# A change to a kernel

A Trainium2 kernel in Tile for eight cores. Each change is traced through the code before it is run; then its result is given, and at the end why.

## The inputs

From the reference program:

~~~python
D_MODEL = 1024
BATCH = 1
SEQ = 512
DEPTH = 2
N_MIXERS = 2
N_GLA_LAYERS = (DEPTH + 1) // 2
N_SWA_LAYERS = DEPTH // 2
GLA_HEADS = 4
GLA_DK = D_MODEL // 2
GLA_DV = D_MODEL
GLA_HK = GLA_DK // GLA_HEADS
GLA_HV = GLA_DV // GLA_HEADS
GLA_GATE_RANK = 16
GLA_GATE_NORMALIZER = 16.0
GLA_CHUNK = 64
GLA_IN = 2 * GLA_DK + 2 * GLA_DV + GLA_GATE_RANK
SWA_HEAD_DIM = 64
SWA_Q_HEADS = D_MODEL // SWA_HEAD_DIM
SWA_GROUP = 8
SWA_KV_HEADS = SWA_Q_HEADS // SWA_GROUP
SWA_WINDOW = 128
SWA_BLOCK = SWA_WINDOW
SWA_IN = (SWA_Q_HEADS + 2 * SWA_KV_HEADS) * SWA_HEAD_DIM
D_FF = 4 * D_MODEL
NORM_EPS = 1e-6
kernel_name = "hybrid_gla_swa_sink_sqrelu_sandwich"
_drawn_inputs = setup_float32
def setup_float32(seed: int = 0) -> dict:
    key = jax.random.key(0)
    ks = jax.random.split(key, 20)
    def dense(k, shape, fan_in):
        return jax.random.normal(k, shape, jnp.float32) * (fan_in ** -0.5)
    def gain(k, shape):
        return 1.0 + 0.05 * jax.random.normal(k, shape, jnp.float32)
    def bias(k, shape):
        return 0.02 * jax.random.normal(k, shape, jnp.float32)
    return {
        "x": jax.random.normal(ks[0], (BATCH, SEQ, D_MODEL), jnp.float32),
        "ln_mix_pre": gain(ks[1], (DEPTH, D_MODEL)),
        "ln_mix_post": gain(ks[2], (DEPTH, D_MODEL)),
        "ln_mlp_pre": gain(ks[3], (DEPTH, D_MODEL)),
        "ln_mlp_post": gain(ks[4], (DEPTH, D_MODEL)),
        "gla_w_in": dense(ks[5], (N_GLA_LAYERS, D_MODEL, GLA_IN), D_MODEL),
        "gla_w_gate_up": dense(ks[6], (N_GLA_LAYERS, GLA_GATE_RANK, GLA_DK), GLA_GATE_RANK),
        "gla_b_gate_up": bias(ks[7], (N_GLA_LAYERS, GLA_DK)),
        "gla_g_norm": gain(ks[8], (N_GLA_LAYERS, GLA_HV)),
        "gla_w_out": dense(ks[9], (N_GLA_LAYERS, GLA_DV, D_MODEL), GLA_DV),
        "swa_w_in": dense(ks[10], (N_SWA_LAYERS, D_MODEL, SWA_IN), D_MODEL),
        "swa_b_in": bias(ks[11], (N_SWA_LAYERS, SWA_IN)),
        "swa_sinks": 0.5 * jax.random.normal(ks[12], (N_SWA_LAYERS, SWA_Q_HEADS), jnp.float32),
        "swa_w_out": dense(ks[13], (N_SWA_LAYERS, SWA_Q_HEADS * SWA_HEAD_DIM, D_MODEL), SWA_Q_HEADS * SWA_HEAD_DIM),
        "swa_b_out": bias(ks[14], (N_SWA_LAYERS, D_MODEL)),
        "mlp_w_up": dense(ks[15], (DEPTH, D_MODEL, D_FF), D_MODEL),
        "mlp_w_down": dense(ks[16], (DEPTH, D_FF, D_MODEL), D_FF),
    }
def setup_float32(seed=0):
    import zlib
    import numpy as np
    out = dict(_drawn_inputs(seed))
    spreads = {}
    factors = {'gla_b_gate_up': 8.0, 'swa_sinks': 8.0}
    for name, (base, spread) in spreads.items():
        noise = np.random.default_rng([zlib.crc32(name.encode()), seed]).standard_normal(out[name].shape)
        drawn = base * np.exp(spread * noise) if base else spread * noise
        out[name] = __import__('jax').numpy.asarray(drawn.astype(out[name].dtype))
    for name, factor in factors.items():
        out[name] = (out[name] * factor).astype(out[name].dtype)
    return out
def setup_inputs():
    return {k: jnp.asarray(v).astype(jnp.bfloat16) for k, v in setup_float32(0).items()}
~~~

## The kernel

This version passes the check below. Parts that the changes do not touch are left out, as marked.

~~~python
import heapq
import math
import concourse.bass as bass
from concourse import mybir
from concourse.masks import make_identity
BF = mybir.dt.bfloat16
F32 = mybir.dt.float32
AF = mybir.ActivationFunctionType
OP = mybir.AluOpType
G8 = [list(range(8))]
EIGHT = ("core_a", "core_b", "hbm")
HEAD = ("core_a", "core_b")
EPS = 1e-6
LNEPS = math.log(EPS)
D = 1024
NC_ = 4
TH = 512 // NC_
TO = TH // 8
NB = TH // 128
JW = 512 // TH
NG = 2 * NB
SLOTS = {"bank": 8, 256: 24, 512: 36, 1024: 10, 2048: 7}
BIAS = {}
SLACK = 0.0
def input_shard_spec():
    return {
        "gla_w_gate_up": (None, None, HEAD),
        "gla_b_gate_up": (None, HEAD),
        "gla_g_norm": (None, "hbm"),
        "gla_w_out": (None, EIGHT, None),
        "swa_sinks": (None, EIGHT),
        "swa_w_out": (None, EIGHT, None),
        "mlp_w_up": (None, None, EIGHT),
        "mlp_w_down": (None, EIGHT, None),
    }
class LT:
    def __init__(self, cls, shape, dtype):
        self.cls, self.shape, self.dtype = cls, shape, dtype
        self.phys = None
        self.users = 0
        self.w, self.r = {}, {}
    @property
    def ap(self):
        n = 1
        for s in self.shape[1:]:
            n *= s
        p = self.phys
        if self.cls == "bank":
            a = p[0 : self.shape[0], :]
            if self.dtype == BF:
                a = a.bitcast(BF)
        else:
            a = p[0 : self.shape[0], :]
            if self.dtype == F32:
                a = a.bitcast(F32)
        a = a[:, 0:n]
        if len(self.shape) == 3:
            a = a.rearrange("p (a b) -> p a b", a=self.shape[1])
        elif len(self.shape) == 4:
            a = a.rearrange("p (a b c) -> p a b c", a=self.shape[1], b=self.shape[2])
        return a
    def __getitem__(self, k):
        return self.ap[k]
class Key:
    cls = None
    def __init__(self):
        self.w, self.r = {}, {}
class Op:
    __slots__ = ("eng", "cost", "fn", "preds", "succs", "tiles", "tag", "path", "idx", "lat", "npred", "ready", "end", "start", "cols")
ENGINES = ("SP", "ACT", "DVE", "POOL", "DMA", "PE")
FILL = (0.15, 3400)
FLIP = {0, 1, 2}
TICK, T0 = 8192 / 2400.0, 8.64
PUSH = {"m13"}
LAT = {"PE": 0.20, "ACT": 0.165, "DVE": 0.15, "POOL": 0.09, "DMA": 0.32, "SP": 0.0}
SAME = {"PE": 0.0, "SP": 0.0, "ACT": 0.15, "DVE": 0.13, "POOL": 0.1, "DMA": 0.0}
class Recorder:
    def __init__(self):
        self.ops = []
        self.tag = ("init", 0)
    def tile(self, cls, shape, dtype):
        return LT(cls, shape, dtype)
    def op(self, eng, cost, fn, r=(), w=(), lat=None, after=(), cols=0):
        o = Op()
        o.cols = cols
        o.eng, o.cost, o.fn, o.tag, o.idx = eng, cost, fn, self.tag, len(self.ops)
        o.lat = LAT[eng] if lat is None else lat
        preds = {}
        def need(p, full):
            if p is None or p is o:
                return
            preds[p] = max(preds.get(p, 0), 1 if full else 0)
        tiles = set()
        def norm(x):
            return x if isinstance(x, tuple) else (x, None)
        for x in r:
            t, sub = norm(x)
            if isinstance(t, LT):
                tiles.add(t)
            for s, p in t.w.items():
                if sub is None or s is None or s == sub:
                    need(p, True)
        for x in w:
            t, sub = norm(x)
            if isinstance(t, LT):
                tiles.add(t)
            for s, p in t.w.items():
                if sub is None or s is None or s == sub:
                    need(p, True)
            for s, ps in t.r.items():
                if sub is None or s is None or s == sub:
                    for p in ps:
                        need(p, True)
        for p in after:
            need(p, True)
        for x in r:
            t, sub = norm(x)
            t.r.setdefault(sub, []).append(o)
        for x in w:
            t, sub = norm(x)
            if sub is None:
                t.w, t.r = {None: o}, {}
            else:
                t.w[sub] = o
                t.r[sub] = []
        o.preds = list(preds)
        o.tiles = list(tiles)
        for t in o.tiles:
            t.users += 1
        o.succs = []
        for p in o.preds:
            p.succs.append(o)
        self.ops.append(o)
        return o
    @staticmethod
    def edge(p, o):
        if p.eng == o.eng:
            return SAME[p.eng]
        return p.lat
    def order(self, bias, slots, slack):
        ops = self.ops
        for o in reversed(ops):
            o.path = o.cost + max((s.path + self.edge(o, s) for s in o.succs), default=0.0)
        for o in ops:
            o.npred = len(o.preds)
            o.ready = 0.0
        prio = {o: o.path + bias.get(o.tag, bias.get(o.tag[0], 0.0)) for o in ops}
        free = {}
        for cls, n in slots.items():
            free[cls] = [(0.0, i) for i in range(n)]
            heapq.heapify(free[cls])
        left = {}
        slot_of = {}
        cand = {e: [] for e in ENGINES}
        engfree = {}
        for o in ops:
            for t in o.tiles:
                left[t] = t.users
            if o.npred == 0:
                cand[o.eng].append(o)
        result = []
        cnt = {}
        def pace(k):
            if cnt.get(k - 1, 0) < 3060:
                return 1.6
            return 1.0 if cnt.get(k - 2, 0) >= 3060 else 0.97
        n = len(ops)
        while len(result) < n:
            best = None
            for e in ENGINES:
                lst = cand[e]
                if not lst:
                    continue
                ef = engfree.get(e, 0.0)
                ests = []
                for o in lst:
                    est = max(ef, o.ready)
                    ok = True
                    want = {}
                    for t in o.tiles:
                        if t not in slot_of:
                            want[t.cls] = want.get(t.cls, 0) + 1
                    for cls, k in want.items():
                        if len(free[cls]) < k:
                            ok = False
                            break
                        est = max(est, free[cls][0][0] if k == 1 else heapq.nsmallest(k, free[cls])[-1][0])
                    if ok:
                        ests.append((est, o))
                if not ests:
                    continue
                t0 = min(x[0] for x in ests)
                if e == "DMA":
                    est, o = min(ests, key=lambda x: (x[1].ready, x[1].idx))
                else:
                    est, o = max(((x[0], x[1]) for x in ests if x[0] <= t0 + slack + 1e-9), key=lambda x: (prio[x[1]], -x[1].idx))
                if best is None or est < best[0]:
                    best = (est, o)
            if best is None:
                raise RuntimeError("no slot: " + str([(e, [(o.tag, [t.cls for t in o.tiles if t not in slot_of]) for o in l[:3]]) for e, l in cand.items() if l]))
            est, o = best
            cost = o.cost
            if o.eng == "PE":
                at = engfree.get("PE", 0.0)
# ... lines 205 to 239 left out
def c_pe(n, cols):
    return n * (cols * 0.000513 + 0.0025)
def c_act(n, psum=True):
    return ((61 if psum else 112) + n) / 1200.0
def c_dve(n, rate=1.0):
    return (n / rate + 66) / 960.0
class Program:
    def __init__(self, R, env):
        self.R = R
        self.E = env
    def act(self, out, in_, func, n, r, w, psum=True, **kw):
        E = self.E
        self.R.op("ACT", c_act(n, psum), lambda: E.nc.scalar.activation(out(), in_(), func, **{k: (v() if callable(v) else v) for k, v in kw.items()}), r, w)
    def acopy(self, out, in_, n, r, w, psum=True):
        E = self.E
        self.R.op("ACT", c_act(n, psum), lambda: E.nc.scalar.copy(out(), in_()), r, w)
    def dve(self, fn, n, r, w, rate=1.0):
        self.R.op("DVE", c_dve(n, rate), fn, r, w)
    def pool(self, fn, us, r, w):
        self.R.op("POOL", us, fn, r, w)
    def mms(self, lst, cols, r, w, real=None):
        E = self.E
        def run():
            for o, a, b, s, t in lst():
                E.nc.tensor.matmul(o, a, b, start=s, stop=t)
        self.R.op("PE", sum(c_pe(1, c) for c in cols), run, r, w, cols=sum(cols) if real is None else real)
    def trs(self, lst, cols, r, w):
        E = self.E
        def run():
            for o, i, idn in lst():
                E.nc.tensor.transpose(o, i, idn)
        self.R.op("PE", sum(c_pe(1, c) for c in cols), run, r, w, cols=sum(cols))
    def load(self, fn, us, w, issue=0.45, after=(), name=None):
        k = Key()
        tag = self.R.tag
        if name:
            self.R.tag = ("L", name)
        self.R.op("SP", issue, fn, (self.spq,), (k, self.spq), lat=0.6, after=after)
        self.R.op("DMA", us, None, (k,), w, lat=1.0)
        self.R.tag = tag
    def send(self, fn, us, r, w, name=None):
        k = Key()
        self.sent[name] = k
        self.R.op("POOL", 0.1, fn, r, (k,), lat=0.4)
        self.R.op("DMA", us, None, (k,), w, lat=0.35)
    def filler(self, t, k):
        def run():
            for _ in range(k):
                self.E.nc.tensor.matmul(t.ap, self.E.ones[:], self.E.ones[:], start=True, stop=True)
        return run
    def setup(self):
        R, E = self.R, self.E
        K = self.K = {}
        self.sent = {}
        self.spq = Key()
        def key(n):
            K[n] = Key()
            return K[n]
        for n in "bgrow pvr pvrB pvB pairs pairsel pmask ident ones epst sd0 S0 gmask smask kv0 pv pv2 xown w_k w_q w_v w_g w_o w_sq w_skv w_so vecs2 wgu sinkf".split():
            key(n)
        for i in range(4):
# ... lines 301 to 309 left out
        def first():
            E.nc.scalar.dma_start(out=E.pvr[0:16, :], in_=E.ins["ln_mix_pre"][:, :].rearrange("l (dt p) -> (l dt) p", p=128))
            E.nc.scalar.preload_act_table_set("natural_log_exp_and_others")
            E.nc.scalar.dma_start(out=E.bgrow[:], in_=E.ins["gla_b_gate_up"][:, :])
            E.nc.scalar.dma_start(out=E.pvr[16:17, :], in_=E.ins["gla_g_norm"][:, :])
        R.op("ACT", 3.0, first, (), (K["pvr"], K["bgrow"]), lat=1.8)
        def xload(i):
            self.load(lambda: E.nc.sync.dma_start(out=E.xt[i][:], in_=E.xin[0, 128 * i : 128 * i + 128, :]), 0.76, (K[f"xt{i}"],), name=f"x{i}")
        def wl(name, col, us):
            self.load(lambda: E.nc.sync.dma_start(out=E.t[name][:], in_=E.gcol(col())), us, (K[name],), name=name)
        def wvg():
            E.nc.sync.dma_start(out=E.t["w_v"][:, :, 0:128], in_=E.gcol(bass.ds(E.pid * 128 + 1024, 128)))
            E.nc.sync.dma_start(out=E.t["w_v"][:, :, 128:144], in_=E.gcol(slice(3072, 3088)))
        xload(0)
        self.load(wvg, 1.91, (K["w_v"],), issue=0.9, name="w_v")
        xload(1)
        self.load(lambda: E.nc.sync.dma_start(out=E.wgu[:], in_=E.ins["gla_w_gate_up"][0, :, :]), 0.05, (K["wgu"],), name="wgu")
        wl("w_k", lambda: bass.ds(E.pid // 2 * 128 + 512, 128), 1.46)
        wl("w_q", lambda: bass.ds(E.pid // 2 * 128, 128), 1.46)
        xload(2)
        wl("w_g", lambda: bass.ds(E.pid * 128 + 2048, 128), 1.46)
        xload(3)
        self.load(lambda: E.nc.sync.dma_start(out=E.t["w_o"][:], in_=E.ins["gla_w_out"][0, :, :]), 0.76, (K["w_o"],), name="w_o")
        def xo():
            for c in range(NC_):
                E.nc.sync.dma_start(out=E.xown[TO * c : TO * c + TO, :], in_=E.xin[0, bass.ds(E.pid * TO + TH * c, TO), :])
        self.load(xo, 0.5, (K["xown"],), issue=0.45 * NC_, name="xo")
        def small():
            for i, nm in enumerate(["ln_mix_post", "ln_mlp_pre", "ln_mlp_post"]):
                E.nc.sync.dma_start(out=E.pvrB[16 * i : 16 * i + 16, :], in_=E.ins[nm][:, :].rearrange("l (dt p) -> (l dt) p", p=128))
            E.nc.sync.dma_start(out=E.pvrB[48:56, :], in_=E.ins["swa_b_out"][0, :].rearrange("(dt p) -> dt p", p=128))
        self.load(small, 0.3, (K["pvrB"],), issue=1.8, name="vec")
        nc = None
        def dconst():
            nc = E.nc
            nc.vector.memset(E.pairs[:], 1.0)
            nc.vector.memset(E.epst[:], EPS)
            nc.vector.memset(E.c40[:], 40.0)
            nc.vector.memset(E.lneps[:], LNEPS)
            nc.vector.memset(E.S_f[:, 0, :], 0.0)
            nc.vector.memset(E.S_b[:, 0, :], 0.0)
            nc.vector.memset(E.kbuf[:, 0, :], 0.0)
            nc.vector.memset(E.vbuf[:, 0, :], 0.0)
# ... lines 353 to 381 left out
        self.load(
            lambda: E.nc.sync.dma_start(out=E.pmask[:], in_=E.pairs[:, bass.ds(E.pid // 2, 1), :].rearrange("p a b -> p (a b)")),
            0.05,
            (K["pmask"],),
            after=(gc,),
            name="pmask",
        )
        pw = R.tile("bank", [128, 128], F32)
        self.mms(lambda: [(pw.ap, E.ones[:], E.ones[:], True, True) for _ in range(56)], [110] * 56, (K["ones"],), (pw,), 128 * 56)
        for n, kr, kp, raw, dst in ((17, "pvr", "pv", "pvr", "pv"), (56, "pvrB", "pvB", "pvrB", "pvB")):
            p = R.tile("bank", [128, n], BF)
# ... lines 393 to 395 left out
            def pvcopy(p=p, dst=dst):
                E.nc.vector.tensor_copy(getattr(E, dst)[:], p.ap)
                if dst == "pvB":
                    for l in range(2):
                        E.nc.vector.tensor_mul(E.wpp[:, l, :], E.w_mixpost[l], E.w_mlppre[l])
            R.op("DVE", 0.15 if n == 17 else 0.35, pvcopy, (p,), (K[kp],))
    def gate(self, name, tile):
        tag, self.R.tag = self.R.tag, ("L", "gate")
        g = self.R.op("POOL", 0.07, lambda: self.E.nc.gpsimd.memset(tile(), 0.0), (self.sent[name],), (Key(),), lat=0.2)
        self.R.tag = tag
        return (g,)
    def late_loads(self, name):
        R, E, K = self.R, self.E, self.K
        def up(l, h, after=()):
            self.load(
                lambda: E.nc.sync.dma_start(
                    out=E.w_up[l][:, 4 * h : 4 * h + 4, :],
                    in_=E.ins["mlp_w_up"][l, 512 * h : 512 * h + 512, :].rearrange("(dt p) c -> p dt c", p=128),
                ),
                1.59,
                ((K[f"w_up{l}"], h),),
                after=after,
                name=f"up{l}",
            )
        def dn(l, h, after=()):
            self.load(
                lambda: E.nc.sync.dma_start(
                    out=E.w_dn[l][:, 2 * h : 2 * h + 2, :],
                    in_=E.ins["mlp_w_down"][l, 256 * h : 256 * h + 256, :].rearrange("(f p) c -> p f c", p=128),
                ),
                1.59,
                ((K[f"w_dn{l}"], h),),
                after=after,
                name=f"dn{l}",
            )
# ... lines 431 to 435 left out
        elif name == "g0":
            def sq():
                E.nc.sync.dma_start(out=E.t["w_sq"][:], in_=E.scol(bass.ds(E.pid * 128, 128)))
            self.load(sq, 1.46, (K["w_sq"],), name="sq", after=self.gate(name, lambda: E.t["w_sq"][0:1, 0, 0:1]))
            kraw = self.kraw = Key()
            def skv():
                E.nc.sync.dma_start(out=E.t["w_skv"][:, :, 0:64], in_=E.scol(bass.ds(E.pid // 4 * 64 + 1024, 64)))
                E.nc.sync.dma_start(out=E.t["w_skv"][:, :, 128:192], in_=E.scol(bass.ds(E.pid // 4 * 64 + 1152, 64)))
            self.load(skv, 1.5, (kraw,), issue=0.9, name="skv")
        elif name == "G0":
            vr = Key()
            def vec():
                b = E.ins["swa_b_in"]
                E.nc.sync.dma_start(out=E.pvr2[0:1, :], in_=b[:, bass.ds(E.pid * 128, 128)])
                for j in range(2):
                    E.nc.sync.dma_start(out=E.pvr2[1:2, 64 * j : 64 * j + 64], in_=b[:, bass.ds(E.pid // 4 * 64 + 1024, 64)])
                E.nc.sync.dma_start(out=E.bvrow[:], in_=b[:, bass.ds(E.pid // 4 * 64 + 1152, 64)])
                E.nc.sync.dma_start(out=E.sink[:], in_=E.ins["swa_sinks"][0, :].partition_broadcast(128))
            so = lambda: E.nc.sync.dma_start(out=E.t["w_so"][:], in_=E.ins["swa_w_out"][0, :, :])
            self.load(so, 0.76, (K["w_so"],), name="so", after=self.gate(name, lambda: E.t["w_so"][0:1, 0:1]))
            self.load(vec, 0.1, (vr,), issue=2.2, name="svec")
            R.tag = ("init", 1)
            self.dve(
                lambda: E.nc.vector.tensor_copy(E.t["w_skv"][:, :, 64:128], E.t["w_skv"][:, :, 0:64]), 512, (self.kraw,), (K["w_skv"],), rate=2
            )
            p = R.tile("bank", [128, 2], BF)
            self.trs(lambda: [(p.ap, E.pvr2[:], E.ident[0:2, 0:2])], [16], (vr, K["ident"]), (p,))
            def cp():
                E.nc.vector.tensor_copy(E.pv2[:], p.ap)
                E.nc.vector.tensor_copy(E.sinkf[:], E.sink[:])
            R.op("DVE", 0.15, cp, (p, vr), (K["pv2"],))
        elif name in ("G1", "G2"):
            h = int(name[1]) - 1
            up(1, h, self.gate(name, lambda: E.w_up[1][0:1, 4 * h, 0:1]))
        elif name in ("M0", "M1"):
            h = int(name[1])
            dn(1, h, self.gate(name, lambda: E.w_dn[1][0:1, 2 * h, 0:1]))
    def first_norm(self, i):
        R, E, K = self.R, self.E, self.K
        ssx, lnx, rx = (R.tile(256, [128, 1], F32) for _ in range(3))
        junk, dg = R.tile(2048, [128, D], BF), R.tile(256, [128, 128], BF)
        self.act(lambda: junk.ap, lambda: E.xt[i][:], AF.Square, 1136, (K[f"xt{i}"],), (junk, ssx), psum=False, accum_out=lambda: ssx.ap)
        self.act(lambda: lnx.ap, lambda: ssx.ap, AF.Ln, 60, (ssx, K["epst"]), (lnx,), psum=False, bias=lambda: E.epst[:], scale=1.0 / D)
        self.act(lambda: rx.ap, lambda: lnx.ap, AF.Exp, 1, (lnx,), (rx,), psum=False, scale=-0.5)
        self.dve(lambda: E.nc.vector.tensor_scalar(dg.ap, E.ident[:], rx.ap, None, op0=OP.mult), 128, (K["ident"], rx), (dg,), rate=2)
        hk = K[f"hT{i * 128 // TH}"]
        for q in range(2):
            ps = R.tile("bank", [128, 4, 128], F32)
            self.mms(
                lambda ps=ps, q=q: [
                    (ps.ap[:, d, :], E.xt[i][:, 512 * q + 128 * d : 512 * q + 128 * d + 128], dg.ap, True, True) for d in range(4)
                ],
                [128] * 4,
                (K[f"xt{i}"], dg),
                (ps,),
            )
            if q == 1 and i == 0:
                for d in range(4):
                    self.act(
                        lambda d=d: E.hT[:, 4 + d, 128 * i : 128 * i + 128],
                        lambda ps=ps, d=d: ps.ap[:, d, :],
                        AF.Copy,
                        128,
                        (ps, K["pv"]),
                        ((hk, (i, q, d)),),
                        scale=lambda d=d: E.w_mixpre[0][:, 4 + d : 5 + d],
                    )
                continue
            self.dve(
                lambda ps=ps, q=q: E.nc.vector.tensor_mul(
                    E.hT[:, 4 * q : 4 * q + 4, 128 * i : 128 * i + 128],
                    ps.ap,
                    E.w_mixpre[0][:, 4 * q : 4 * q + 4].unsqueeze(2).to_broadcast([128, 4, 128]),
                ),
                512,
                (ps, K["pv"]),
                ((hk, (i, q)),),
            )
    def own_x(self):
        R, E, K = self.R, self.E, self.K
        ps = R.tile("bank", [128, 8, 64], BF)
        self.trs(
            lambda: [(ps.ap[:, d, :], E.xown[:, d * 128 : d * 128 + 128], E.ident[0:64, 0:64]) for d in range(8)],
            [64] * 8,
            (K["xown"], K["ident"]),
            (ps,),
        )
        self.xr = []
        for c in range(NC_):
            t = R.tile(512 * 4 // NC_, [128, 8, TO], F32)
            self.dve(lambda t=t, c=c: E.nc.vector.tensor_copy(t.ap, ps.ap[:, :, c * TO : c * TO + TO]), 8 * TO, (ps,), (t,))
            self.xr.append(t)
        self.e2 = [None] * NC_
    def b8(self, v):
        return v.unsqueeze(2).to_broadcast([128, 8, TO])
    def bt(self, t):
        return t.ap.unsqueeze(1).to_broadcast([128, 8, TO])
    OWNC = 512 * 4 // NC_
    def otile(self):
        return self.R.tile(self.OWNC, [128, 8, TO], F32)
    def sumsq(self, src, rd, psum, pt, off):
        E = self.E
        sq = self.R.tile(self.OWNC // 2, [128, 8, TO], BF)
        self.act(lambda: sq.ap, src, AF.Square, 8 * TO, rd, (sq,), psum=psum)
        self.mms(
            lambda: [(pt.ap[:, off : off + TO], E.ones[:], sq.ap[:, d, :], d == 0, d == 7) for d in range(8)],
            [max(TO, 48)] * 8,
            (sq, self.K["ones"]),
            (pt,),
            8 * TO,
        )
        return lambda: pt.ap[:, off : off + TO]
    def power(self, src, rd, e, psum=True):
        E, R = self.E, self.R
        ln, r = R.tile(256, [128, TO], F32), R.tile(256, [128, TO], F32)
        self.act(lambda: ln.ap, src, AF.Ln, 128 if psum else TO, tuple(rd) + (self.K["epst"],), (ln,), psum=psum, bias=lambda: E.epst[:], scale=1.0 / D)
        self.act(lambda: r.ap, lambda: ln.ap, AF.Exp, TO, (ln,), (r,), psum=False, scale=e)
        return r
    def gather(self, y, name):
        E = self.E
        k = Key()
        def run():
            E.gather(name, y.ap)
        self.send(run, 0.73 * 4 / NC_, (y,), (k,), name)
        return k
    def scatter(self, pkeys, name):
        E, R = self.E, self.R
        f, k = Key(), Key()
        if name in PUSH:
            self.send(lambda: E.push(name), 0.73 * 4 / NC_, pkeys, (k,), name)
            return k
        self.send(lambda: E.flag(name), 0.05, pkeys, (f,), name + "f")
        self.send(lambda: E.reduce(name), 1.46 * 4 / NC_, (f,) + pkeys, (k,), name)
        return k
    def proj_out(self, w, wkey, rhs, rtiles, nf, name):
        R, E = self.R, self.E
        pkeys = tuple(Key() for _ in range(8 // JW))
        for d2 in range(8 // JW):
            ps = R.tile("bank", [128, JW, TH], F32)
            self.mms(
                lambda ps=ps, d2=d2: [
                    (ps.ap[:, j, :], w(f, d2 * JW + j), rhs(f), f == 0, f == nf - 1) for j in range(JW) for f in range(nf)
                ],
                [TH] * (JW * nf),
                tuple(rtiles) + (wkey,),
                (ps,),
            )
            o = lambda d2=d2: E.part[name][:].rearrange("p s (d t) -> p d s t", d=8)[:, JW * d2 : JW * d2 + JW, :, :]
            i = lambda ps=ps: ps.ap.rearrange("p j (s t) -> p j s t", s=8)
            if d2 % 2 == 0:
                self.dve(lambda o=o, i=i: E.nc.vector.tensor_copy(o(), i()), 512, (ps,), (pkeys[d2],))
            else:
                self.acopy(o, i, 512, (ps,), (pkeys[d2],))
        return self.scatter(pkeys, name)
    def owned(self, rk, name):
        E = self.E
        pt = self.R.tile("bank", [128, 512], F32)
        n = 8 * TO
        if name not in PUSH:
            return (lambda: E.mred[name][:].rearrange("p (d t) -> p d t", d=8)), (rk,), False, pt
        self.mms(
            lambda: [(pt.ap[:, 0:n], E.ident[:], E.recv[name][:, r, :], r == 0, r == 7) for r in range(8)], [n] * 8, (rk, self.K["ident"]), (pt,)
        )
        return (lambda: pt.ap[:, 0:n].rearrange("p (d t) -> p d t", d=8)), (pt,), True, pt
    def mulw(self, out, m, psum, w, r, wr):
        E, n = self.E, 8 * TO
        if psum:
            self.dve(lambda: E.nc.vector.tensor_mul(out(), m(), w()), n, r, wr)
        else:
            self.pool(lambda: E.nc.gpsimd.tensor_mul(out(), m(), w()), 0.36, r, wr)
    def own_mixer(self, rk, rname, c, l, name, bias):
        R, E, K = self.R, self.E, self.K
        n = 8 * TO
        xo = self.xr[c]
        u = self.otile()
        self.pool(lambda: E.nc.gpsimd.tensor_mul(u.ap, xo.ap, self.b8(E.w_mlppre[l])), 0.36, (xo, K["pvB"]), (u,))
        m, rd, psum, pt = self.owned(rk, rname)
        if bias:
            mb = self.otile()
            self.dve(lambda m=m: E.nc.vector.tensor_add(mb.ap, m(), self.b8(E.b_out)), n, rd + (K["pvB"],), (mb,))
            m, rd, psum = (lambda: mb.ap), (mb,), False
        ss = self.sumsq(m, rd, psum, pt, 8 * TO)
        t1, t3 = self.otile(), self.otile()
        self.dve(lambda: E.nc.vector.tensor_mul(t1.ap, m(), self.b8(E.wpp[:, l, :])), n, rd, (t1,))
        self.mulw(lambda: t3.ap, m, psum, lambda: self.b8(E.w_mixpost[l]), rd, (t3,))
        r = self.power(ss, (pt,), -0.5)
        y1, y = self.otile(), R.tile(self.OWNC // 2, [128, 8, TO], BF)
        self.dve(lambda: E.nc.vector.tensor_mul(y1.ap, t1.ap, self.bt(r)), n, (t1, r), (y1,))
        self.dve(lambda: E.nc.vector.tensor_add(y.ap, y1.ap, u.ap), n, (y1, u), (y,))
        k = self.gather(y, name)
        x1, xn = self.otile(), self.otile()
        self.pool(lambda: E.nc.gpsimd.tensor_mul(x1.ap, t3.ap, self.bt(r)), 0.41, (t3, r), (x1,))
        self.pool(lambda: E.nc.gpsimd.tensor_add(xn.ap, x1.ap, xo.ap), 0.41, (x1, xo), (xn,))
        self.xr[c] = xn
        ss2 = self.sumsq(lambda: xn.ap, (xn,), False, pt, 9 * TO)
        ln2, e2 = R.tile(256, [128, TO], F32), R.tile(256, [128, TO], F32)
        self.act(lambda: ln2.ap, ss2, AF.Ln, 128, (pt, K["epst"]), (ln2,), bias=lambda: E.epst[:], scale=1.0 / D)
        self.act(lambda: e2.ap, lambda: ln2.ap, AF.Exp, TO, (ln2, K["epst"]), (e2,), psum=False, scale=2.0, bias=lambda: E.lneps[:])
        self.e2[c] = e2
        return k
    def own_mlp(self, rk, rname, c, l, name):
        R, E, K = self.R, self.E, self.K
        n = 8 * TO
        m, rd, psum, pt = self.owned(rk, rname)
        ss = self.sumsq(m, rd, psum, pt, 8 * TO)
        e2 = self.e2[c]
        xo = self.xr[c]
        t1 = self.otile()
        self.mulw(lambda: t1.ap, m, psum, lambda: self.b8(E.w_mlppost[l]), rd + (K["pvB"],), (t1,))
        var, lnv, rc = (R.tile(256, [128, TO], F32) for _ in range(3))
        self.dve(lambda: E.nc.vector.scalar_tensor_tensor(var.ap, ss(), 1.0 / D, e2.ap, op0=OP.mult, op1=OP.add), TO, (pt, e2), (var,))
        self.act(lambda: lnv.ap, lambda: var.ap, AF.Ln, TO, (var,), (lnv,), psum=False)
        self.act(lambda: rc.ap, lambda: lnv.ap, AF.Exp, TO, (lnv,), (rc,), psum=False, scale=-0.5)
        x1 = self.otile()
        self.dve(lambda: E.nc.vector.tensor_mul(x1.ap, t1.ap, self.bt(rc)), n, (t1, rc), (x1,))
        if l == 0:
            xn = self.otile()
            self.dve(lambda: E.nc.vector.tensor_add(xn.ap, x1.ap, xo.ap), n, (x1, xo), (xn,))
            self.xr[c] = xn
            y0 = self.otile()
            self.pool(lambda: E.nc.gpsimd.tensor_mul(y0.ap, xn.ap, self.b8(E.w_mixpre[1])), 0.36, (xn,), (y0,))
            r2 = self.power(self.sumsq(lambda: xn.ap, (xn,), False, pt, 9 * TO), (pt,), -0.5)
            y = R.tile(self.OWNC // 2, [128, 8, TO], BF)
            self.dve(lambda: E.nc.vector.tensor_mul(y.ap, y0.ap, self.bt(r2)), n, (y0, r2), (y,))
            return self.gather(y, name)
        if c in FLIP:
            xb = R.tile(self.OWNC // 2, [128, TO, 8], BF)
            self.dve(lambda: E.nc.vector.tensor_add(xb.ap.rearrange("p t d -> p d t"), x1.ap, xo.ap), n, (x1, xo), (xb,))
            pf = R.tile("bank", [128, 128], BF)
            self.trs(lambda: [(pf.ap, xb.ap.rearrange("p t d -> p (t d)"), E.ident[:])], [128], (xb, K["ident"]), (pf,))
            fo = R.tile(256, [128, 128], BF)
            self.acopy(lambda: fo.ap, lambda: pf.ap, 128, (pf,), (fo,))
            k = Key()
            self.send(lambda: E.final(c, fo.ap), 0.73 * 4 / NC_, (fo,), (k,))
            def store_flip():
                E.nc.sync.dma_start(
                    out=E.out[0, c * TH : c * TH + TH, :].rearrange("(r t) (d p) -> (t d) r p", r=8, d=8),
                    in_=E.fin[c][:].rearrange("q o (r p) -> q (o r) p", r=8),
                )
            k2 = Key()
            R.op("SP", 0.1, store_flip, (k,), (k2,), lat=0.6)
            R.op("DMA", 1.46, None, (k2,), (), lat=1.6)
            return None
        xb = R.tile(self.OWNC // 2, [128, 8, TO], BF)
        self.dve(lambda: E.nc.vector.tensor_add(xb.ap, x1.ap, xo.ap), n, (x1, xo), (xb,))
        fo = R.tile(2048, [TO, D], BF)
        for q in range(2):
            pf = R.tile("bank", [TO, 4, 128], BF)
            self.trs(
                lambda q=q, pf=pf: [(pf.ap[:, d, :], xb.ap[:, 4 * q + d, :], E.ident[:]) for d in range(4)], [128] * 4, (xb, K["ident"]), (pf,)
            )
            o = lambda q=q: fo.ap[:, 512 * q : 512 * q + 512]
            i = lambda pf=pf: pf.ap.rearrange("t a b -> t (a b)")
            if q == 0:
                self.acopy(o, i, 512, (pf,), ((fo, q),))
            else:
                self.dve(lambda o=o, i=i: E.nc.vector.tensor_copy(o(), i()), 512, (pf,), ((fo, q),), rate=2)
        k = Key()
        self.send(lambda: E.final(c, fo.ap), 0.73 * 4 / NC_, (fo,), (k,))
        def store():
            E.nc.sync.dma_start(out=E.out[0, c * TH : c * TH + TH, :].rearrange("(p f) d -> p f d", f=NB), in_=E.fin[c][:])
        k2 = Key()
        R.op("SP", 0.1, store, (k,), (k2,), lat=0.6, after=())
        R.op("DMA", 0.8 * 4 / NC_, None, (k2,), (), lat=1.6)
    def gla(self, c):
        R, E, K, S = self.R, self.E, self.K, self.S
        nc = E.nc
        hk = K[f"hT{c}"]
        def rhs(d):
            return E.hT[:, d, TH * c : TH * c + TH]
        def ft():
            return R.tile(512 * 4 // NC_, [128, TH], F32)
        def bt():
            return R.tile(256 * 4 // NC_, [128, TH], BF)
        def g3(t):
            return t.ap.rearrange("p (a b) -> p a b", b=64)
        pv = R.tile("bank", [128, NB, 144], F32)
        for b in range(NB):
            self.mms(
                lambda b=b: [
                    (pv.ap[:, b, :], E.hT[:, d, TH * c + 128 * b : TH * c + 128 * b + 128], E.t["w_v"][:, d, :], d == 0, d == 7)
                    for d in range(8)
                ],
                [144] * 8,
                (hk, K["w_v"]),
                (pv,),
            )
        gl = R.tile(256, [128, NB, 16], BF)
        self.acopy(lambda: gl.ap, lambda: pv.ap[:, :, 128:144], 16 * NB, (pv,), (gl,))
        v = R.tile(256 * NB, [128, NB, 128], BF)
        self.acopy(lambda: v.ap, lambda: pv.ap[:, :, 0:128], 128 * NB, (pv,), (v,))
        pgl = R.tile("bank", [16, TH], BF)
        self.trs(lambda: [(pgl.ap[:, 128 * b : 128 * b + 128], gl.ap[:, b, :], E.ident[:]) for b in range(NB)], [128] * NB, (gl, K["ident"]), (pgl,))
        glT = R.tile(256 * 4 // NC_, [16, TH], BF)
        self.dve(lambda: E.nc.vector.tensor_copy(glT.ap, pgl.ap), TH, (pgl,), (glT,))
        pz = R.tile("bank", [128, 128], F32)
        self.mms(
            lambda: [(pz.ap, glT.ap, E.wgu[:], True, False), (pz.ap, E.ones[0:1, :], E.bgrow[:], False, True)],
            [128, 128],
            (glT, K["wgu"], K["ones"], K["bgrow"]),
            (pz,),
        )
        az, mz, ez, lz, la, enb = (ft() for _ in range(6))
        self.act(lambda: az.ap, lambda: pz.ap, AF.Abs, TH, (pz,), (az,))
        self.act(lambda: mz.ap, lambda: pz.ap, AF.Relu, TH, (pz,), (mz,), scale=-1.0)
        self.act(lambda: ez.ap, lambda: az.ap, AF.Exp, TH, (az,), (ez,), psum=False, scale=-1.0)
        self.act(lambda: lz.ap, lambda: ez.ap, AF.Ln, TH, (ez,), (lz,), psum=False, bias=1.0)
        self.pool(lambda: E.nc.gpsimd.tensor_add(la.ap, mz.ap, lz.ap), 0.41, (mz, lz), (la,))
        pbc = R.tile("bank", [128, 2, 128], F32)
        self.mms(lambda: [(pbc.ap, la.ap, E.cum[:], True, True)], [256] * 4, (la, K["gmask"]), (pbc,), 256)
        ebe = R.tile(1024, [128, 2, TH], F32)
        self.act(lambda: ebe.ap, lambda: pbc.ap, AF.Exp, 2 * TH, (pbc,), (ebe,), scale=-1.0 / 16)
        self.act(lambda: enb.ap, lambda: pbc.ap[:, 0, :], AF.Exp, TH, (pbc,), (enb,), scale=1.0 / 16)
        pqk = R.tile("bank", [128, 2, TH], F32)
        for j, w in ((1, "w_k"), (0, "w_q")):
            self.mms(
                lambda j=j, w=w: [(pqk.ap[:, j, :], E.t[w][:, d, :], rhs(d), d == 0, d == 7) for d in range(8)], [TH] * 8, (hk, K[w]), (pqk,)
            )
        ke, qd, ki = bt(), bt(), bt()
        self.dve(lambda: E.nc.vector.tensor_mul(ke.ap, pqk.ap[:, 1, :], ebe.ap[:, 1, :]), TH, (pqk, ebe), (ke,))
        self.dve(
            lambda: E.nc.vector.scalar_tensor_tensor(qd.ap, pqk.ap[:, 0, :], float(128**-0.5), ebe.ap[:, 0, :], op0=OP.mult, op1=OP.mult),
            TH,
            (pqk, ebe),
            (qd,),
        )
        self.dve(lambda: E.nc.vector.tensor_mul(ki.ap, pqk.ap[:, 1, :], enb.ap), TH, (pqk, enb), (ki,))
        pke = R.tile("bank", [128, NB, 128], BF)
        self.trs(
            lambda: [(pke.ap[:, b, :], ke.ap[:, 128 * b : 128 * b + 128], E.ident[:]) for b in range(NB)], [128] * NB, (ke, K["ident"]), (pke,)
        )
        keT = R.tile(256 * NB, [128, NB, 128], BF)
        self.acopy(lambda: keT.ap, lambda: pke.ap, 128 * NB, (pke,), (keT,))
        pat = R.tile("bank", [128, NB, 128], F32)
        def atm():
            return [(pat.ap[:, b, :], ki.ap[:, 128 * b : 128 * b + 128], qd.ap[:, 128 * b : 128 * b + 128], True, True) for b in range(NB)]
        self.mms(atm, [128] * NB, (ki, qd), (pat,))
        am = R.tile(256 * NB, [128, NB, 128], BF)
        self.dve(
            lambda: E.nc.vector.tensor_mul(am.ap, pat.ap, E.cum[:, 0, :].unsqueeze(1).to_broadcast([128, NB, 128])), 128 * NB, (pat, K["gmask"]), (am,)
        )
        for b in range(NB):
            ps = [R.tile("bank", [128, 128], F32) for _ in range(2)]
            self.mms(
                lambda b=b, ps=ps: [
                    (ps[u].ap, keT.ap[64 * u : 64 * u + 64, b, :], v.ap[64 * u : 64 * u + 64, b, :], True, True) for u in range(2)
                ],
                [128, 128],
                (keT, v),
                tuple(ps),
            )
            for u in range(2):
                k = 2 * b + u
                g = NG * c + k
                self.dve(
                    lambda k=k, g=g, p=ps[u]: E.nc.vector.scalar_tensor_tensor(
                        E.S_f[:, g + 1, :], E.S_f[:, g, :], ebe.ap[:, 0, 64 * k + 63 : 64 * k + 64], p.ap, op0=OP.mult, op1=OP.add
                    ),
                    150,
                    (ps[u], ebe, S[g]),
                    ((S[g + 1], "f"),),
                )
                self.pool(
                    lambda g=g: E.nc.gpsimd.tensor_copy(E.S_b[:, g + 1, :], E.S_f[:, g + 1, :]), 0.24, ((S[g + 1], "f"),), ((S[g + 1], "b"),)
                )
        pg = R.tile("bank", [128, TH], F32)
        self.mms(lambda: [(pg.ap, E.t["w_g"][:, d, :], rhs(d), d == 0, d == 7) for d in range(8)], [TH] * 8, (hk, K["w_g"]), (pg,))
        gm, eg, lg, rg, sg = (ft() for _ in range(5))
        self.act(lambda: gm.ap, lambda: pg.ap, AF.Relu, 180, (pg, K["epst"]), (gm,), bias=lambda: E.c40[:])
# ... lines 805 to 808 left out
        po = R.tile("bank", [128, TH], F32)
        def om():
            for b in range(NB):
                yield (po.ap[:, 128 * b : 128 * b + 128], v.ap[:, b, :], am.ap[:, b, :], True, False)
                for u in range(2):
                    k = 2 * b + u
                    yield (po.ap[:, 64 * k : 64 * k + 64], E.S_b[:, NG * c + k, :], qd.ap[:, 64 * k : 64 * k + 64], False, u == 1)
        self.mms(om, [128, 64, 64] * NB, (v, am, qd) + tuple(S[NG * c + k] for k in range(NG)), (po,))
        o2 = R.tile(256 * NB, [128, TH], BF)
        self.act(lambda: o2.ap, lambda: po.ap, AF.Square, TH, (po,), (o2,))
        pss = R.tile("bank", [1, TH], F32)
        self.mms(lambda: [(pss.ap, E.ones[:, 0:1], o2.ap, True, True)], [TH], (o2, K["ones"]), (pss,))
        ssr = R.tile(256 * NB, [1, TH], BF)
# ... lines 822 to 824 left out
        pst = R.tile("bank", [128, TH], F32)
        self.mms(lambda: [(pst.ap, E.pmask[:], E.ssb[c][:], True, True)], [TH], (sk, K["pmask"]), (pst,))
        ls, rs, os_ = ft(), ft(), ft()
        self.act(lambda: ls.ap, lambda: pst.ap, AF.Ln, 180, (pst, K["epst"]), (ls,), bias=lambda: E.epst[:], scale=1.0 / 256)
# ... lines 829 to 831 left out
        self.dve(lambda: E.nc.vector.tensor_mul(og.ap, os_.ap, rs.ap), TH, (os_, rs), (og,))
        return self.proj_out(lambda f, d: E.t["w_o"][:, d * 128 : d * 128 + 128], K["w_o"], lambda f: og.ap, (og,), 1, f"g{c}")
    def mlp(self, hk, hname, c, l):
        R, E, K = self.R, self.E, self.K
        acts = []
        for f2 in range(4 // JW):
            ps = R.tile("bank", [128, JW, TH], F32)
# ... lines 839 to 847 left out
            ru, a = R.tile(1024, [128, JW, TH], BF), R.tile(1024, [128, JW, TH], BF)
# ... lines 849 to 859 left out
    def swa(self, hk, hname, c):
        R, E, K = self.R, self.E, self.K
        bl = NB * c
        hc = R.tile(2048 * 4 // NC_, [128, 8, TH], BF)
# ... lines 864 to 872 left out
        pqk = [R.tile("bank", [128, TH], F32) for _ in range(2)]
# ... lines 874 to 883 left out
        q = R.tile(256 * NB, [128, TH], BF)
# ... lines 885 to 894 left out
        pv = R.tile("bank", [128, NB, 64], F32)
        def vm():
            for b in range(NB):
                for d in range(8):
                    yield (pv.ap[:, b, :], hc.ap[:, d, 128 * b : 128 * b + 128], E.t["w_skv"][:, d, 128:192], d == 0, False)
                yield (pv.ap[:, b, :], E.ones[0:1, :], E.bvrow[:], False, True)
# ... lines 901 to 904 left out
        mx, nmx, dsk, esk, sums, den, rden = (R.tile(256, [128, 2, NB], F32) for _ in range(7))
        e, pr = {}, {}
        psc = [R.tile("bank", [128, NB, 256], F32) for _ in range(2)]
        def scm():
            for b in range(NB):
                for kh in range(2):
                    for u in range(2):
                        usl = slice(64 * u, 64 * u + 64)
                        yield (
                            psc[u].ap[:, b, 128 * kh : 128 * kh + 128],
                            q.ap[usl, 128 * b : 128 * b + 128],
                            E.kbuf[usl, bl + b + kh, :],
                            True,
                            True,
                        )
# ... lines 920 to 923 left out
        for u in range(2):
            for b in range(NB):
                var = 0 if bl + b == 0 else 1
                sm = sms[u, b] = R.tile(1024, [128, 256], F32)
# ... lines 928 to 944 left out
        for u in range(2):
            for b in range(NB):
                t = e[u, b] = R.tile(512, [128, 256], BF)
# ... lines 948 to 961 left out
        for u in range(2):
            for b in range(NB):
                t = pr[u, b] = R.tile(512, [128, 256], BF)
# ... lines 965 to 971 left out
        oT = R.tile(256 * NB, [128, TH], BF)
        for b in range(NB):
            pT_ = R.tile("bank", [128, 4, 128], BF)
# ... lines 975 to 982 left out
            pT = R.tile(1024, [128, 4, 128], BF)
            self.dve(lambda p=pT_, t=pT: E.nc.vector.tensor_copy(t.ap, p.ap), 512, (pT_,), (pT,), rate=2)
            po = R.tile("bank", [128, 2, 128], F32)
# ... lines 986 to 996 left out
    def record(self):
        R = self.R
        self.setup()
        for i in range(4):
            R.tag = ("X", i)
            self.first_norm(i)
        R.tag = ("init", 0)
        self.own_x()
        self.late_loads("start")
# ... lines 1006 to 1031 left out
def kernel(tc, ins, outs):
    nc = tc.nc
    E = Env()
    E.nc, E.ins, E.out = nc, ins, outs[0]
    E.pid = nc.sync.partition_id()
    R = Recorder()
    P = Program(R, E)
    R.filler = P.filler
    P.record()
    seq, _ = R.order(BIAS, SLOTS, SLACK)
    ET = mybir.EngineType
    with (
        tc.sbuf_pool(name="const", bufs=1) as cp,
        tc.psum_pool(name="ps", bufs=1) as pp,
    ):
        E.xin = ins["x"]
        gw = ins["gla_w_in"][0, :, :].rearrange("(dt p) c -> p dt c", p=128)
        sw = ins["swa_w_in"][0, :, :].rearrange("(dt p) c -> p dt c", p=128)
        E.gcol = lambda s: gw[:, :, s]
        E.scol = lambda s: sw[:, :, s]
        T = lambda name, shape, dt: cp.tile(shape, dt, name=name)
        E.xt = [T(f"xt{i}", [128, D], BF) for i in range(4)]
        E.pvr = T("pvr", [17, 128], BF)
        E.wgu = T("wgu", [16, 128], BF)
        E.t = {n: T(n, [128, 8, c], BF) for n, c in dict(w_k=128, w_q=128, w_v=144, w_g=128, w_sq=128, w_skv=192).items()}
        E.t["w_o"] = T("w_o", [128, D], BF)
        E.t["w_so"] = T("w_so", [128, D], BF)
        E.w_up = [T(f"w_up{l}", [128, 8, 512], BF) for l in range(2)]
        E.w_dn = [T(f"w_dn{l}", [128, 4, D], BF) for l in range(2)]
        E.xown = T("xown", [64, D], BF)
        E.ident = T("ident", [128, 128], BF)
        E.ones = T("ones", [128, 128], BF)
        E.epst = T("epst", [128, 1], F32)
        E.c40 = T("c40", [128, 1], F32)
        E.lneps = T("lneps", [128, 1], F32)
        E.S_f = T("S_f", [128, 9, 128], F32)
        E.S_b = T("S_b", [128, 9, 128], BF)
        E.cum = T("cum", [128, 2, 128], F32)
        E.bgrow = T("bgrow", [1, 128], BF)
        E.smask = T("smask", [128, 2, 256], F32)
        E.kbuf = T("kbuf", [128, 5, 128], BF)
        E.vbuf = T("vbuf", [128, 5, 128], BF)
        E.pv = T("pv", [128, 17], F32)
        E.pvB = T("pvB", [128, 56], F32)
        E.pvrB = T("pvrB", [56, 128], BF)
        E.pairs = T("pairs", [8, 4, 128], BF)
        E.pmask = T("pmask", [8, 128], BF)
        E.wpp = T("wpp", [128, 2, 8], F32)
        E.pvr2 = T("pvr2", [2, 128], BF)
        E.pv2 = T("pv2", [128, 2], F32)
        E.bvrow = T("bvrow", [1, 64], BF)
        E.sink = T("sink", [128, 2], BF)
        E.sinkf = T("sinkf", [128, 2], F32)
        E.hT = T("hT", [128, 8, 512], BF)
        pv = E.pv
        pvB = E.pvB
        E.w_mixpre = [pv[:, 8 * l : 8 * l + 8] for l in range(2)]
        E.w_mixpost = [pvB[:, 8 * l : 8 + 8 * l] for l in range(2)]
        E.w_mlppre = [pvB[:, 16 + 8 * l : 24 + 8 * l] for l in range(2)]
        E.w_mlppost = [pvB[:, 32 + 8 * l : 40 + 8 * l] for l in range(2)]
        E.b_out, E.g_nrm = pvB[:, 48:56], pv[:, 16:17]
        E.b_q, E.b_k = E.pv2[:, 0:1], E.pv2[:, 1:2]
        E.part = {n: T("p_" + n, [128, 8, 8 * TO], BF) for c in range(NC_) for n in (f"g{c}", f"m0{c}", f"s{c}", f"m1{c}")}
        E.mred = {n: T("r_" + n, [128, 8 * TO], BF) for n in E.part}
        E.fl = {n: T("f_" + n, [8, 8], BF) for n in E.part}
        E.hbuf = {n: T("h_" + n, [128, 8, 8 * TO], BF) for c in range(NC_) for n in (f"G{c}", f"M{c}", f"W{c}")}
        E.fin = [T(f"fin{c}", [128, NB, D], BF) for c in range(NC_)]
        E.hv = lambda n: E.hbuf[n][:].rearrange("p r (d t) -> p r d t", d=8)
        phys = {}
        for cls, n in SLOTS.items():
            if cls == "bank":
                phys[cls] = [pp.tile([128, 512], F32, name=f"bank{i}") for i in range(n)]
            else:
                phys[cls] = [T(f"s{cls}_{i}", [128, cls // 2], BF) for i in range(n)]
        E.ssb = [T(f"ssb{c}", [8, TH], BF) for c in range(NC_)]
        recv = {n: T("v_" + n, [128, 8, 8 * TO], BF) for n in PUSH}
        E.recv = recv
# ... lines 1109 to 1111 left out
            def exchange(dst, src, **kw):
                s = sems.pop()
                inc = cc.remote_dma_broadcast_einops(dst, src, remote_sem=s, **kw)
                cc.wait_inc(s, inc, acquire=[dst])
# ... lines 1116 to 1118 left out
            def flag(n):
                s = flags[n] = sems.pop()
                src = E.part[n][0:1, 0, 0 : 8 * TO : TO]
                flags[n] = (s, cc.remote_dma_broadcast_einops(E.fl[n][:], src, remote_sem=s, repeat="R p f -> S (R p) f"))
            def reduce(n):
                s, inc = flags[n]
                cc.wait_inc(s, inc, acquire=[E.fl[n][:]], block_collective=True)
                E.reads.append(
                    cc.remote_dma_broadcast_einops(E.mred[n][:], E.part[n][:], remote_sem=read, reduce="R p S f -> S p f", op=OP.add)
                )
# ... lines 1129 to 1131 left out
            def final(c, fo):
                if c in FLIP:
                    exchange(E.fin[c][:].rearrange("q o (r p) -> q (o r) p", r=8), fo, repeat="R p f -> S p R f")
                elif NB == 1:
                    exchange(E.fin[c][:, 0, :], fo, repeat="R p d -> S (R p) d")
                else:
                    exchange(E.fin[c][:], fo, repeat="R (p f) d -> S (R p) f d", sizes={"f": NB})
# ... lines 1139 to 1147 left out
~~~

## The check

Each version is built for the chip and then run in the instruction-level simulator with its race detector on. The run must end, and the outputs must be finite and agree with the reference within bounds. A version can fail by a data race, a semaphore race, a deadlock, NaN or inf, wrong values, a read of memory that it has not written, or a refusal by the build. The simulator fills memory that was never written with NaN and refuses most reads of bytes that still belong to an earlier tile. Tile gives a tile its slot at its first write; tiles of one tag take their slots in the order in which the code first writes them, while other ready work may be reordered; a deadlock over slots is found when the kernel is built.

## Change 1, to the kernel above

~~~diff
--- before.py
+++ after.py
@@ -20,8 +20,8 @@
 JW = 512 // TH
 NG = 2 * NB
 SLOTS = {"bank": 8, 256: 24, 512: 36, 1024: 10, 2048: 7}
-BIAS = {}
-SLACK = 0.0
+BIAS = {('G', 0): -35.3, ('G', 1): -74.5, ('G', 2): -75.0, ('G', 3): -157.3, ('L', 'dn0'): -197.5, ('L', 'dn1'): 241.3, ('L', 'gate'): -67.1, ('L', 'pmask'): -12.6, ('L', 'skv'): 292.5, ('L', 'so'): 76.1, ('L', 'sq'): -201.0, ('L', 'svec'): -267.7, ('L', 'up0'): -101.0, ('L', 'up1'): -541.9, ('L', 'vec'): 15.0, ('L', 'w_g'): -51.6, ('L', 'w_k'): 198.1, ('L', 'w_o'): 185.0, ('L', 'w_q'): -218.9, ('L', 'w_v'): 33.9, ('L', 'wgu'): -140.5, ('L', 'x0'): -9.5, ('L', 'x1'): 135.0, ('L', 'x2'): 179.3, ('L', 'x3'): 62.0, ('L', 'xo'): -320.7, ('M', 0): 148.4, ('M', 1): 132.3, ('M', 2): -131.2, ('M', 3): 318.9, ('N', 0): -258.0, ('N', 1): -145.3, ('N', 2): -53.3, ('N', 3): 239.9, ('W', 0): -3.0, ('W', 1): -213.3, ('W', 2): 141.7, ('W', 3): 164.7, ('X', 0): -418.0, ('X', 1): -231.7, ('X', 2): -15.6, ('X', 3): -139.8, ('init', 0): -199.3, ('init', 1): 194.2, ('oG', 0): -5.8, ('oG', 1): -201.6, ('oG', 2): -288.7, ('oG', 3): -169.4, ('oM', 0): 8.5, ('oM', 1): 95.5, ('oM', 2): 558.6, ('oM', 3): 613.7, ('oN', 0): 427.5, ('oN', 1): -190.9, ('oN', 2): 169.4, ('oN', 3): -86.1, ('oW', 0): 24.4, ('oW', 1): -286.8, ('oW', 2): 22.2, ('oW', 3): -5.3}
+SLACK = 0.1
 def input_shard_spec():
     return {
         "gla_w_gate_up": (None, None, HEAD),
~~~

### Trace

1. Hunk, line one: `BIAS = {}` becomes a dict from tags such as `('G', 0)`, `('L', 'gate')`, `('init', 0)` to offsets between -541.9 and 613.7. Line two: `SLACK` goes 0.0 to 0.1. Both reach only `R.order(BIAS, SLOTS, SLACK)`. No shape or tag of a pool is altered; the emission order, the choice of physical slots and which semaphore each name gets are.

2. How do the numbers act? `prio = o.path + bias.get(o.tag, bias.get(o.tag[0], 0.0))`, then on each engine except DMA the maximum of `prio` is taken among ops with `x[0] <= t0 + slack + 1e-9`. Bias therefore ranks only ops already in `cand`. The initial candidates have `o.npred == 0`; the lines that add successors are left out. A key that no op carries is simply never looked up.

3. Can reordering break a recorded dependency? `op` makes a predecessor of every writer of a read or written tile and every reader of a written one. Example for `pbc`: mms writes, two activations read, each after it. On real buffers Tile tracks accesses in emission order and makes the semaphores, so two LTs sharing `bank3` in a new order are still serialized. Banks are physical tiles made once (`bufs=1`), so no Tile slot rotates.

4. Which reads lack a key, and so rely on luck? `y0` reads `E.w_mixpre[1]` with only `(xn,)`; that is in `pv`, and xn descends from `hT`, written under `K["pv"]`: closed. `gm` reads `c40` under `K["epst"]`, written in the same `dconst`. `t3` and `t1` in `own_mixer` read `w_mixpost` and `E.wpp` with `rd = (rk,)` only. `wpp` is written by `pvcopy`, key `pvB`, and in `own_mixer` only `u` (plus `mb`) names it.

5. Does `t1` of chunk 0 ever precede `pvcopy`? The tag of `pvcopy` appears to be `('init', 0)`, bias -199.3, below G0 (-35.3), G1 (-74.5), G2 and oG0 (-5.8). `rk` needs `proj_out`, which needs `rs` from `pst`, which reads `K["pmask"]`. Loads chain through `self.spq`, read and written, so the `vec` issue precedes the `pmask` issue; its DMA is ready earlier too. The `pvrB` transpose is thus ready around when `pst` can first run.

6. From there PE must stay filled within 0.1 us of its free time with better-ranked work for the transpose to be passed over, and DVE likewise for the copy. After `pst` come Ln, Exp, a multiply, eight projections, evacuation, a flag and a reduce costing 1.46 with further latencies. A GLA chunk holds roughly 7000 PE columns, under 4 us at 0.000513 per column, while its chain crosses ACT, DVE and POOL many times. PE and DVE gaps well over 0.1 us are expected, so the low-ranked work slips in. Not a proof, but the margin is several microseconds.

7. Can the SP order be upset? Loads are chained by `spq`, so biases such as `('L', 'up1')` -541.9 cannot permute them. `gate` on POOL waits on `self.sent[name]`, recorded earlier, and each gated load names its gate in `after`. The dependency graph stays acyclic.

8. Could cores disagree over collectives? The order is computed from costs and tags, never from `E.pid`, so all eight emit the same sequence. `reduce(n)` waits on flags of `n`, and `(f,) + pkeys` puts `flag(n)` before it everywhere. `sems.pop()` is called the same number of times; names get other semaphores, identically on each core. The waits on `read` are left out and not guessed at.

9. Can slots run out and raise "no slot"? Classes: 8 banks, 24, 36, 10, 7. `own_mixer` holds `pt` without needing another bank until `ss2`. In `gla`, roughly v, keT, am, qd and ki of class 256 are held per chunk: about 20 if all four stood there together, against 24. G0 outranks later G's, and the state chain S[g] drains it first. In the SWA phase W2 (141.7) and W3 (164.7) outrank W1 (-213.3), but presumably they share the `kbuf` chain and so hold little before W1 advances. Class 2048 takes an `hc` per chunk, four of seven. A tight spot, no demonstrated exhaustion.

10. Weighing: every recorded edge survives, the collectives stay uniform, and the load chain is fixed. The riskiest access is the `E.wpp` read in `t1`, covered in effect by the `spq` chain and idle PE time; slot exhaustion ranks next. The forecast is a pass.

Verdict before the run: it passes the check (chance of passing: 83 in 100).

### Result

The version read memory that it had not written, or went out of bounds.

~~~text
concourse.bass_interp.WorkerFailure: Worker process crashed during simulation: 1 (exit code 1), 2 (exit code 1), 3 (exit code 1), 4 (exit code 1), 5 (exit code 1), 6 (exit code 1), 7 (exit code 1), 8 (exit code 1)
Worker 1 raised RuntimeError: Attempt to read data for sbuf tensor pvB_134 (id: 38) accessed memory that's uninitialized
(The other workers' errors are in this exception's `raised`, and on stderr.)
~~~

## Trying a fix

Step 4 found it. The uninitialized `pvB_134` is `E.pvB`, which `t3` reads through `E.w_mixpost` under `rd = (rk,)`. The new `BIAS` lets that read be emitted before `pvcopy`. Both `t3` and `t1` (`E.wpp`) need `K["pvB"]`, whatever the ranks.

~~~diff
--- before.py
+++ after.py
@@ -617,6 +617,6 @@
         ss = self.sumsq(m, rd, psum, pt, 8 * TO)
         t1, t3 = self.otile(), self.otile()
-        self.dve(lambda: E.nc.vector.tensor_mul(t1.ap, m(), self.b8(E.wpp[:, l, :])), n, rd, (t1,))
-        self.mulw(lambda: t3.ap, m, psum, lambda: self.b8(E.w_mixpost[l]), rd, (t3,))
+        self.dve(lambda: E.nc.vector.tensor_mul(t1.ap, m(), self.b8(E.wpp[:, l, :])), n, rd + (K["pvB"],), (t1,))
+        self.mulw(lambda: t3.ap, m, psum, lambda: self.b8(E.w_mixpost[l]), rd + (K["pvB"],), (t3,))
         r = self.power(ss, (pt,), -0.5)
         y1, y = self.otile(), R.tile(self.OWNC // 2, [128, 8, TO], BF)
~~~

Both products now have `pvcopy` as a predecessor, so no bias can put them before the writes of `pvB` and `wpp`. No cycle arises: `op` takes predecessors only from ops already recorded, and `pvcopy` is recorded in `setup`, before both products. No tile is added. The longer path of `pvcopy` shifts the order, which could expose a shortage of slots or another read without a key in a left-out line. No shortage of slots shows in the printed code, so a pass is likely. Chance of passing: 83 in 100.

The patched version passed the check.

The run confirms that with both edges the biased order passes in the simulator; the patched version was not run on a chip. The patch cures the fault and keeps `BIAS` and `SLACK` whole. It gives up only the freedom to start `t1` and `t3` before `pvcopy`. No run tested either line alone, so the `E.wpp` edge on `t1` is supported by the code, not proven by a run. The printed lines show no other read of `pvB` or `wpp` that lacks a recorded path from `pvcopy`.

## Why change 1 failed

The recorder's `op` builds edges only from `r`, `w` and `after`, and Tile orders a read of `pvB` only after writes of it already emitted; a read emitted before the write does not wait for it. The first part comes from the code, and the run's message bears out the second. In the first version nothing recorded protected these lines in a call without `bias`: the critical-path order, with empty `BIAS`, put `pvcopy` first. In a call with `bias` both lines read `mb`, which names the key, so there the order was already recorded. A chip would read whatever SBUF held, giving wrong products, on the failing emission order.

The trace in hindsight. Step 4 found the exact hole, and step 6 closed it by "the low-ranked work slips in", a timing estimate that even admits "Not a proof". That `u` names the key does not help, since `t1` and `t3` do not read `u`.

Step 6 also left out that an op can be held back by more than its engine: the `pvrB` transpose also needs a free bank. Its margin of "several microseconds" was false, since in this order the read was emitted before the copy. Step 5's `spq` chain orders load issues only, not the transpose or the copy. Step 10's "covered in effect" should have been an open fault. Steps 5 and 10 weigh only `t1` and its read of `E.wpp`, while the read that the message reports is of `pvB`, which is the one in `t3`. The slot worry of step 9 was reported by neither run, and the patched version built and passed with the same `SLOTS`.

To carry over. When a change alters a scheduler's priorities, check every read of a shared constant for its own key in the recorded `r` list, or for a path of recorded predecessors that leads back to the op that writes the constant, as `y0` has; an order that holds only by estimated timing is an open fault, not a closed one.
